# A change to a kernel

A Trainium2 kernel in Tile. Each change is traced through the code before it is run; then its result is given, and at the end why.

## The inputs

From the reference program:

~~~python
D_MODEL = 1024
BATCH = 1
SEQ = 256
DEPTH = 1
CHUNK = 64
Q_BLOCK = 2 * CHUNK
HEAD_DIM = 64
CONV_CH = 256
CONV_W = 3
SB_HEADS = 6
FOX_HEADS = 6
SB_DIM = SB_HEADS * HEAD_DIM
FOX_DIM = FOX_HEADS * HEAD_DIM
D_MIX = CONV_CH + SB_DIM + FOX_DIM
D_IN = 3 * CONV_CH + 3 * SB_DIM + 3 * FOX_DIM + FOX_HEADS
N_MOD = 6
N_EXPERTS = 32
TOP_K = 4
D_EXPERT = D_MODEL
SWIGLU_ALPHA = 1.702
SWIGLU_LIMIT = 7.0
EPS = 1e-6
DEPTH_2 = 2
CTX_LEN = 256
GRID_W = 64
NA_HEADS = 6
NA_WIN_ROWS = 8
NA_WIN_COLS = 16
GLA_HEADS = 4
GLA_DK = 32
GLA_DV = 64
GLA_RANK = 16
GLA_GATE_NORM = 16.0
GLA_CHUNK = 64
GQA_Q_HEADS = 6
GQA_KV_HEADS = 2
GQA_REP = GQA_Q_HEADS // GQA_KV_HEADS
Q_BLOCK_2 = 128
ROPE_THETA = 10000.0
ROPE_AXIS_PAIRS = HEAD_DIM // 4
FFN_HIDDEN = ((8 * D_MODEL + 3 * 256 - 1) // (3 * 256)) * 256
NA_W = NA_HEADS * HEAD_DIM
GLA_KW = GLA_HEADS * GLA_DK
GLA_VW = GLA_HEADS * GLA_DV
GQA_QW = GQA_Q_HEADS * HEAD_DIM
GQA_KVW = GQA_KV_HEADS * HEAD_DIM
LN_EPS = 1e-5
def setup_inputs(seed=0):
    out = dict(first_inputs(seed))
    for name, value in second_inputs(seed + 1).items():
        if name != "x":
            out[name + "_2"] = value
    return out
def setup_inputs(seed=0):
    import zlib
    import numpy as np
    out = dict(_drawn_inputs(seed))
    spreads = {}
    factors = {'sb_q_g': 5.863,
     'sb_k_g': 6.691,
     'fox_q_g': 6.221,
     'fox_k_g': 4.97,
     'router_b': 3.468,
     'b_mlp1': 8.0,
     'b_mlp2': 8.0,
     'ctx_2': 4.228,
     'b_ada_2': 5.556,
     'na_rpb_2': 64.0,
     'gla_wa2_2': 6.472,
     'gla_ba_2': 45.082,
     'gla_norm_w_2': 8.0,
     'gqa_qnorm_w_2': 8.0,
     'gqa_knorm_w_2': 8.0}
    for name, (base, spread) in spreads.items():
        noise = np.random.default_rng([zlib.crc32(name.encode()), seed]).standard_normal(out[name].shape)
        drawn = base * np.exp(spread * noise) if base else spread * noise
        out[name] = jnp.asarray(drawn.astype(out[name].dtype))
    for name, factor in factors.items():
        out[name] = (out[name] * factor).astype(out[name].dtype)
    return out
~~~

## The kernel

This version passes the check below. Parts that the changes do not touch are left out, as marked.

~~~python
import math
from itertools import chain
from contextlib import ExitStack
import numpy as np
import concourse.bass as bass
import concourse.tile as tile
from concourse import mybir
from concourse.masks import make_identity
from concourse._compat import with_exitstack
F32 = mybir.dt.float32
F32R = mybir.dt.float32r
I32 = mybir.dt.int32
# ... lines 13 to 16 left out
AX = mybir.AxisListType
PSUM = bass.MemoryType.PSUM
P = 128
T = 256
D = 1024
KC = 8
NE = 32
EPS = 1e-6
NEG = -1e30
RAWS = 5
SHARE = 2.0
# ... lines 28 to 34 stand in the diff
LN_EPS = 1e-5
ALPHA = 4.0 ** 0.25
GLA_SCALE = 32 ** -0.5
GLA_GATE_NORM = 16.0
class Weights:
    def __init__(self, nc, pool, name, width, raws, halves=0, ahead=2, pool_every=1 << 30, queue=None):
        self.nc, self.pool, self.name, self.width = nc, pool, name, width
        self.raws, self.halves, self.ahead, self.pool_every = raws, halves, ahead, pool_every
        self.queue = queue or nc.sync
        self.order, self.parts = [], {}
        self.used = self.loaded = self.cut = 0
    def plan(self, srcs, split=True, pieces=1):
        for src in srcs:
# ... lines 48 to 50 left out
            m = src.shape[-1] // pieces
            for h in range(pieces):
                self.order.append((src[:, h * m:(h + 1) * m], split))
    def take(self, held=0):
        nc, i = self.nc, self.used
        self.used += 1
        while self.loaded < min(len(self.order), i - held + self.raws):
            src, _ = self.order[self.loaded]
            if callable(src):
                src = src()
            n = src.shape[-1]
            t = self.pool.tile([P, self.width], F32, name=f"{self.name}_raw", bufs=self.raws)
            self.queue.dma_start(t[:, :n], src)
            self.parts[self.loaded] = t[:, :n]
            self.loaded += 1
        while self.cut < min(self.loaded, i + self.ahead):
            r = self.parts[self.cut]
            if self.order[self.cut][1]:
# ... lines 69 to 71 left out
                hi = self.pool.tile([P, self.width], F32R, name=f"{self.name}_hi", bufs=self.halves)[:, :n]
                lo = self.pool.tile([P, self.width], F32R, name=f"{self.name}_lo", bufs=self.halves)[:, :n]
# ... lines 74 to 80 left out
        keep = self.order, self.parts, self.used, self.loaded, self.cut
        self.order, self.parts, self.used, self.loaded, self.cut = [], {}, 0, 0, 0
# ... lines 83 to 86 left out
class Build:
    def __init__(self, ctx, tc, io):
# ... lines 89 to 92 left out
        self.const = ctx.enter_context(tc.tile_pool(name="const", bufs=1))
        self.constants()
    def constants(self):
        nc, p = self.nc, self.const
        nc.scalar.preload_act_table_set("natural_log_exp_and_others")
        ident = p.tile([P, P], F32, name="ident")
        make_identity(nc, ident)
        self.ident = ident
        ones = p.tile([P, P], F32, name="ones")
        nc.gpsimd.memset(ones, 1.0)
        self.ones = ones
# ... lines 104 to 109 left out
        nc.gpsimd.affine_select(tri_gt, ones, [[-1, P]], ALU.is_gt, 0.0, base=0, channel_multiplier=1)
        tri_le = p.tile([P, P], F32, name="tri_le")
        nc.gpsimd.affine_select(tri_le, ones, [[1, P]], ALU.is_ge, 0.0, base=0, channel_multiplier=-1)
        tri_lt = p.tile([P, P], F32, name="tri_lt")
        nc.gpsimd.affine_select(tri_lt, ones, [[1, P]], ALU.is_gt, 0.0, base=0, channel_multiplier=-1)
        self.tri_gt, self.tri_le, self.tri_lt = tri_gt, tri_le, tri_lt
        causal = p.tile([P, P], F32, name="causal")
        iota = p.tile([P, NE], F32, name="iota32")
        nc.gpsimd.iota(iota, [[1, NE]], base=0, channel_multiplier=0, allow_small_or_imprecise_dtypes=True)
        bsel = p.tile([P, NE], F32, name="bsel")
        nc.vector.tensor_reduce(bsel, ident.rearrange("p (j v) -> p v j", j=4), AX.X, ALU.add)
        tmp = causal[:, 0:NE]
        number = p.tile([P, 1], F32, name="number32")
        nc.vector.tensor_tensor(tmp, bsel, iota, op=ALU.mult)
        nc.vector.tensor_reduce(number, tmp, AX.X, ALU.add)
        self.iota, self.bsel, self.number = iota, bsel, number
# ... lines 126 to 135 left out
    def all(steps):
        for _ in steps:
            pass
    def split(self, hi, lo, src):
        self.nc.scalar.activation(hi, src, AF.Copy)
        self.nc.vector.tensor_tensor(lo, src, hi.bitcast(F32), op=ALU.subtract)
    def mm3(self, out, lhs, rhs, start, stop):
        nc = self.nc
        (lh, ll), (rh, rl) = lhs, rhs
# ... lines 145 to 152 stand in the diff
        nc.scalar.activation(out, out, AF.Exp, scale=-0.5)
    def sigmoid(self, out, x):
        nc = self.nc
        nc.scalar.activation(out, x, AF.Exp, scale=-1.0)
        nc.vector.tensor_scalar(out, out, 1e38, None, op0=ALU.min)
        nc.scalar.activation(out, out, AF.Ln, bias=1.0)
        nc.scalar.activation(out, out, AF.Exp, scale=-1.0)
    def silu_cols(self, c, n, tmp, pool, name):
        nc = self.nc
        e = tmp.tile([P, KC, n], F32, name=f"{name}_e")
        nc.scalar.activation(e, c, AF.Exp, scale=-1.0)
# ... lines 164 to 169 left out
    def ada(self, w, sc, nv, out, bias, pool, slabs, ones=()):
        nc = self.nc
        n = len(slabs)
        ps = self.bank()
        for i in range(n):
            k = 0
            while k < KC:
                part = w.take()
                for c in range(0, part.shape[-1], 512):
                    j = k % 4
                    nc.tensor.matmul(ps[32 * j:32 * j + 32], sc[:, k, 12 - nv * i:44 - nv * i], part[:, c:c + 512],
# ... lines 181 to 187 left out
        pt = self.bank()
# ... lines 189 to 196 left out
        for s in slabs:
            if s // 2 in ones:
                nc.gpsimd.tensor_scalar(out[:, :, s * 4:s * 4 + 4], out[:, :, s * 4:s * 4 + 4], 1.0, None, op0=ALU.add)
    def ada_by_hand(self, w, sc, out, bias, pool, s, one=False):
# ... lines 201 to 203 left out
        while k < KC:
            part = w.take()
            for c in range(0, part.shape[-1], 512):
                v = sc[:, k, 12:13]
                if k == 0:
                    nc.vector.tensor_scalar(acc, part[:, c:c + 512], v, None, op0=ALU.mult)
                else:
                    nc.vector.scalar_tensor_tensor(acc, part[:, c:c + 512], v, acc, op0=ALU.mult, op1=ALU.add)
                k += 1
        yield
        ps = self.bank()
        for j in range(4):
            nc.tensor.transpose(ps[:, j * P:(j + 1) * P], acc[:, j * P:(j + 1) * P], self.ident)
        z = out[:, 0, s * 4:s * 4 + 4]
        nc.vector.tensor_reduce(z, ps.rearrange("p (j q) -> p j q", j=4), AX.X, ALU.add)
        nc.vector.tensor_tensor(z, z, bias[:, s * 4:s * 4 + 4], op=ALU.add)
# ... lines 220 to 222 left out
    def headnorm(self, src, out, gains, p2, ps1, tag="ps"):
        nc = self.nc
        for j in range(0, len(src), 2):
            m = min(2, len(src) - j)
            sq = p2.tile([P, 2, T], F32, name="sq", bufs=1)
            for i in range(m):
                nc.scalar.activation(sq[:, i], src[j + i], AF.Square)
            pq = ps1.tile([P, 512], F32, name=tag)
            nc.tensor.matmul(pq[:, 0:m * T], self.blk, sq[:, 0:m], start=True, stop=True)
            nc.scalar.activation(sq[:, 0:m], pq[:, 0:m * T], AF.Ln, bias=self.eps, scale=1.0 / 64)
# ... lines 233 to 244 stand in the diff
            f.plan([io["w_ada_2"][l, s] for l, n in ((0, range(8, 12)), (1, range(4))) for s in n], False, 2)
            vec = p.tile([P, 105], F32, name="vec")
            nc.sync.dma_start(vec, io["vec1"])
            c, n1g, bada, qkg, ong, n2g, cw = (vec[:, 0:8], vec[:, 8:16], vec[:, 16:64], vec[:, 64:68],
                                               vec[:, 68:76], vec[:, 76:84], vec[:, 84:90])
            x = keep["x1"]
            nc.sync.dma_start(x, io["x"])
            rowb = p.tile([P, 38], F32, name="rowb")
            wflog = p.tile([P, KC, 6], F32, name="wflog")
            wr = p.tile([P, KC, NE], F32, name="wr")
            def load_rest():
                nc.sync.dma_start(rowb, io["rowb1"])
                nc.sync.dma_start(wflog, io["w_flog"])
                nc.sync.dma_start(wr, io["router_w"])
# ... lines 259 to 266 stand in the diff
            for k in range(KC):
                nc.scalar.activation(xn[:, k], x[:, k], AF.Square)
                nc.tensor.matmul(d, self.ones, xn[:, k], start=k == 0, stop=k == KC - 1)
            self.rstd(rs, d, D, self.eps)
            for k in range(0, KC, 2):
# ... lines 272 to 279 stand in the diff
                    next(one)
                    next(two)
# ... lines 282 to 304 stand in the diff
                    nc.vector.scalar_tensor_tensor(x[:, k], self.part(acc, k), mod[:, 0, 16 + k:17 + k], x[:, k], op0=ALU.mult, op1=ALU.add)
                    sq.append(p2.tile([P, T], F32, name="sq", bufs=3))
                    nc.scalar.activation(sq[k], x[:, k], AF.Square)
                    if k > 1:
# ... lines 309 to 341 stand in the diff
                        for i in range(4):
# ... lines 343 to 349 stand in the diff
        a1 = p.tile([P, 8], F32, name="a1v")
        nc.vector.scalar_tensor_tensor(a1, mod[:, 0, 8:16], 1.0, n1g, op0=ALU.add, op1=ALU.mult)
        zf = p.tile([P, 2, 6], F32, name="zf")
        pz = [ps.tile([P, 512], F32, name="ps")[:, 0:6] for _ in range(2)]
        def gates(full, k):
            for t in range(2):
                nc.tensor.matmul(pz[t], full[:, t * P:(t + 1) * P], wflog[:, k], start=k == 0, stop=k == KC - 1)
        self.all(self.modulated(xn, mod[:, 0, 0:8], a1, u, p2, gates))
        for t in range(2):
            nc.vector.tensor_tensor(zf[:, t], pz[t], rowb[:, 0:6], op=ALU.add)
        yT = xn
# ... lines 361 to 425 left out
            d = ps.tile([P, 512], F32, name="ps")
# ... lines 427 to 462 left out
    def stick(self, j, qT, kT, v, yT, p2, ps):
# ... lines 464 to 471 left out
            z = ps.tile([P, 512], F32, name="ps")[:, 0:384]
# ... lines 473 to 477 left out
        nc.scalar.activation(t, t, AF.Exp, scale=-1.0)
        nc.scalar.activation(t, t, AF.Ln, bias=1.0)
# ... lines 480 to 487 left out
        for h in range(2):
            rest = ps.tile([P, 512], F32, name="ps")
# ... lines 490 to 497 left out
        o = ps.tile([P, 512], F32, name="ps")
# ... lines 499 to 505 left out
    def fox(self, j, qT, kT, v, qr, kr, yT, p2, ps):
# ... lines 507 to 510 left out
        for h in range(2):
            r = slice(h * 64, h * 64 + 64)
            hd = 2 * j + h
            s = ps.tile([P, 512], F32, name="ps")
            for qc, lo, n in ((1, 0, T), (0, T, P)):
                d = s[:, lo:lo + n]
# ... lines 517 to 519 left out
                nc.tensor.matmul(d[:, n - P:n], self.ident, self.causal, start=False, stop=True)
            nc.vector.tensor_reduce(m[:, h, 0:1], s[:, 0:T], AX.X, ALU.max, negate=True)
            nc.vector.tensor_reduce(m[:, h, 1:2], s[:, T:384], AX.X, ALU.max, negate=True)
            for i, sl in enumerate((slice(0, T), slice(T, 384))):
                nc.scalar.activation(e[:, h, sl], s[:, sl], AF.Exp, bias=m[:, h, i:i + 1], accum_out=su[:, h, i:i + 1])
# ... lines 525 to 527 left out
        for h in range(2):
            for i, sl in enumerate((slice(0, T), slice(T, 384))):
                nc.vector.tensor_scalar(e[:, h, sl], e[:, h, sl], su[:, h, i:i + 1], None, op0=ALU.mult)
        yield 0.0
        for h in range(2):
            pt = ps.tile([P, 512], F32, name="ps")
            for c in range(3):
                nc.tensor.transpose(pt[:, c * P:(c + 1) * P], e[:, h, c * P:(c + 1) * P], self.ident)
            nc.scalar.activation(eT[:, h], pt[:, 0:384], AF.Copy)
        yield 0.4
        o = ps.tile([P, 512], F32, name="ps")
        for c, (a, b, i) in enumerate(((T, 384, 0), (0, P, 0), (P, T, 1))):
            for h in range(2):
                vc = slice((2 * j + h) * 64, (2 * j + h) * 64 + 64)
                nc.tensor.matmul(o[h * 64:h * 64 + 64, 0:P] if c == 0 else o[h * 64:h * 64 + 64, P:T], v[:, i, vc], eT[:, h, a:b],
                                 start=c < 2, stop=c != 1)
        nc.vector.tensor_copy(yT[:, 5 + j], o[:, 0:T])
# ... lines 545 to 576 stand in the diff
        nc.vector.tensor_scalar(slot, slot, -1.0, None, op0=ALU.add)
        nc.vector.reciprocal(s4, s4)
        for t in range(2):
# ... lines 580 to 607 stand in the diff
        for t in range(2):
            nc.tensor.transpose(pt[0:NE, T + t * P:T + (t + 1) * P], keep["gate"][:, t], self.ident)
        slotT = p.tile([NE, T], F32, name="slotT")
        nc.vector.tensor_copy(slotT, pt[0:NE, 0:T])
        nc.scalar.activation(gateT, pt[0:NE, T:512], AF.Copy)
        pt = ps.tile([P, 512], F32, name="m")
        for i, v in enumerate((slotT, gateT)):
            for t in range(2):
                nc.tensor.matmul(pt[:, 64 * i + t * NE:64 * i + (t + 1) * NE], v[:, t * P:(t + 1) * P], perm[0:NE], start=True, stop=True)
        slot, gate = keep["rslot"], keep["rgate"]
        nc.vector.tensor_copy(slot, pt[:, 0:64].rearrange("p (t e) -> p t e", t=2))
        nc.scalar.activation(gate, pt[:, 64:P].rearrange("p (t e) -> p t e", t=2), AF.Copy)
        val = p.tile([P, 2, 16, 6], F32R, name="val")
        tok = p.tile([P, 2, 16], F32, name="tok")
        nc.gpsimd.iota(tok, [[P, 2], [0, 16]], base=1, channel_multiplier=1, allow_small_or_imprecise_dtypes=True)
        for i in (0, 5):
            nc.gpsimd.tensor_copy(val[:, :, :, i], tok)
        for i, u0, u1, r0 in ((1, 0, 16, 0), (3, 0, 8, 24), (3, 8, 16, 16)):
            g, hi = gate[:, :, r0:r0 + u1 - u0], val[:, :, u0:u1, i]
            nc.scalar.activation(hi, g, AF.Copy)
# ... lines 628 to 663 stand in the diff
            number = p.tile([P, T], F32, name="number")
            nc.gpsimd.iota(number, [[1, T]], base=0, channel_multiplier=0, allow_small_or_imprecise_dtypes=True)
            gateT = p.tile([NE, T], F32, name="gateT")
            b2 = [p2.tile([NE, 512], F32, name="b2", tag="yl") for _ in range(2)]
            for hf in range(2):
# ... lines 669 to 677 stand in the diff
            Z = ((0, 64, 0), (64, 64, 0))
            units = [(X, (u, 24 + u)) for u in range(8)] + [(Y, (8 + u, 16 + u)) for u in range(8)]
            def weights(ids):
                at = lambda src, e, *i: (lambda: src[(bass.ds(e(), 1),) + i].rearrange("a p c -> p (a c)"))
                out = [at(io["w_mlp1"], e, c, h) for c in range(4) for h in range(2) for e in ids]
                return out + [at(io["w_mlp2"], e, j) for j in range(4) for e in ids]
            def expert(r):
                reg = []
                def get():
                    if not reg:
                        reg.append(nc.values_load(keep["ids"][0:1, r:r + 1], engines=[mybir.EngineType.SP], min_val=0, max_val=NE - 1))
                    return reg[0]
                return get
            def across(xs, out):
                pt = ps.tile([P, 512], F32, name="m")
                for i in range(4):
                    nc.tensor.transpose(pt[:, i * P:(i + 1) * P], xs[:, i * P:(i + 1) * P], self.ident)
                nc.scalar.activation(out, pt, AF.Copy)
            def held(kind, slots):
                rows = p2.tile([P, 2, P], F32R, name="rows")
                for t in range(2):
                    for lo, n, e in kind:
                        nc.vector.tensor_scalar(rows[:, t, lo:lo + n], keep["place"][:, lo - first0(kind, e):lo - first0(kind, e) + n],
                                                slots(t, e), None, op0=ALU.is_equal)
                return rows
            def first0(kind, e):
                return min(lo for lo, _, d in kind if d == e)
            def inward(rows):
                xT = p2.tile([P, KC, P], F32, name="xT", bufs=1)
                for h in range(2):
                    pt = ps.tile([P, 512], F32, name="m")
                    for i in range(4):
                        c = slice((4 * h + i) * P, (4 * h + i + 1) * P)
                        for t in range(2):
                            for z in range(2):
                                nc.tensor.matmul(pt[:, i * P:(i + 1) * P], keep["h2"][z][:, t, c], rows[:, t], start=t + z == 0, stop=t + z == 2)
# ... lines 714 to 755 left out
                    nc.vector.scalar_tensor_tensor(x[:, k + i], d[:, i * T:(i + 1) * T], keep["gate2"][:, k + i:k + i + 1], x[:, k + i],
                                                   op0=ALU.mult, op1=ALU.add)
# ... lines 758 to 783 left out
            def unit(kind, n, xT, bl, behind=None, ahead=None):
                aT = p2.tile([P, KC, P], F32, name="aT", bufs=1)
                waiting = None
                for b in range(2):
                    u = []
                    for v in range(2):
# ... lines 790 to 792 left out
                        if waiting is not None and v == 0:
# ... lines 794 to 841 left out
            most = nc.values_load(keep["most"][0:1, 0:1], min_val=0, max_val=T)
            with tc.tile_pool(name="past", bufs=1) as pf, tc.If(most > 0):
                ctr = pf.tile([P, 1], F32, name="ctr")
                nc.vector.memset(ctr, 0.0)
                ids = pf.tile([P, NE], F32, name="idsf")
                nc.gpsimd.iota(ids, [[1, NE]], base=0, channel_multiplier=0, allow_small_or_imprecise_dtypes=True)
                place = pf.tile([P, 2, P], F32, name="placef")
# ... lines 849 to 851 left out
                cap = pf.tile([P, NE], F32, name="capf")
# ... lines 853 to 855 left out
                    nc.vector.tensor_tensor(keep["rslot"][:, t], keep["rslot"][:, t], cap, op=ALU.subtract)
                with tc.For_i(0, NE, 1) as i:
# ... lines 858 to 862 left out
                        nc.vector.tensor_tensor(both[:, t], keep["rslot"][:, t], one, op=ALU.mult)
                        nc.vector.tensor_tensor(both[:, 2 + t], keep["rgate"][:, t], one, op=ALU.mult)
# ... lines 865 to 869 left out
                    for v in range(2):
                        with tc.If(past > v * P):
                            after = w.apart(weights([lambda: expert_id]))
                            rows = pf.tile([P, 2, P], F32, name="rowsf")
                            held_r = pf.tile([P, 2, P], F32R, name="rowsr")
                            val = pf.tile([P, 2, 2], F32, name="valf")
                            pt = ps.tile([P, 512], F32, name="m")
# ... lines 877 to 882 left out
                            lg = pf.tile([P, 2], F32, name="lgf")
# ... lines 884 to 913 left out
        for n, shape in (("vec2", [P, 16 + 96 + 6 + 64]), ("ba_rows", [P, 2, 2 * P]), ("wa2", [32, 2, 2 * P]),
                         ("rot", [P, P]), ("cs", [P, 2, T]), ("tri64", [P, 2, 2 * P])):
# ... lines 916 to 928 left out
    def ada2(self, w, l, slabs, pool):
        nv, out, bias = self.mod2_args(l)
        return self.ada(w, self.sc2, nv, out, bias, pool, slabs, (1, 4))
    def modulated(self, x, shift, scale, u, p2, also=None, normed=None):
        nc = self.nc
        uh, ul = u
        if normed:
            row, centre = normed
# ... lines 937 to 952 left out
    def weave(self, gens, fill=None, share=0.0):
# ... lines 954 to 1002 left out
    def projections(self, l, s, u, o, w, p2, ps, tag, full, done):
# ... lines 1004 to 1010 left out
        def to(out, scale=1.0):
# ... lines 1012 to 1016 left out
        def rotated(*srcs):
            for t in srcs if s == 0 else ():
                pr = ps.tile([P, 512], F32, name=tag)
                nc.tensor.matmul(pr[:, 0:T], c2["rot"], t, start=True, stop=True)
                tmp = p2.tile([P, T], F32, name="rope")
# ... lines 1022 to 1043 left out
        nc.scalar.activation(lt, lt, AF.Exp, scale=-1.0)
        nc.scalar.activation(lt, lt, AF.Ln, bias=1.0)
# ... lines 1046 to 1089 left out
    def attend(self, units, yh, yl, p2, ps, tag):
        nc = self.nc
        live, bias = {}, {}
        def ahead(n):
            if n < len(units) and units[n]["bias"] is not None:
                bias[n] = p2.tile([P, 2, T], F32, name="bias")
                nc.sync.dma_start(bias[n], units[n]["bias"])
        ahead(0)
        for n in range(len(units) + 2):
# ... lines 1099 to 1119 left out
            if 0 <= n - 1 < len(units):
# ... lines 1121 to 1126 left out
                for h in range(2):
                    pt = ps.tile([P, 512], F32, name=tag)
# ... lines 1129 to 1144 left out
    def part(acc, k):
        return acc[k // 2][:, k % 2 * T:(k % 2 + 1) * T] if isinstance(acc, list) else acc[:, k]
    def columns(self, acc, y, ks, first, last, w, ps, tag, after=None):
# ... lines 1148 to 1174 left out
        def sums(z, k, last=False):
# ... lines 1176 to 1210 left out
    def affine(self, mod, i, l, which, p):
        nc = self.nc
        shift, scale = mod[:, 24 * i:24 * i + 8], mod[:, 24 * i + 8:24 * i + 16]
# ... lines 1214 to 1219 left out
    def ffn(self, u, w, acc, p, p2, ps, tag, after=None, beside=None):
# ... lines 1221 to 1223 left out
        for j in range(FC):
# ... lines 1225 to 1238 left out
            hh = p.tile([P, T], F32R, name="hh", bufs=4)
            hl = p.tile([P, T], F32R, name="hl", bufs=4)
# ... lines 1241 to 1250 left out
    def context(self, w, ps, tag, saved):
        nc, tc, io = self.nc, self.tc, self.io
        one = lambda n: tc.tile_pool(name=n, bufs=1, side="right")
        two = lambda n: tc.tile_pool(name=n, bufs=2, side="right")
# ... lines 1255 to 1283 left out
        mod = [m[:, 1] for m in self.mod2]
# ... lines 1285 to 1319 left out
    def latent(self, w, x, saved, out, ps, tag):
        nc, tc, io = self.nc, self.tc, self.io
        one = lambda n: tc.tile_pool(name=n, bufs=1)
        two = lambda n: tc.tile_pool(name=n, bufs=2)
        with one("l1") as p, two("l2") as p2:
            def halves(*names):
                return [p.tile([P, KC, T], F32R, name=n) for n in names]
            for l in range(2):
                mod = self.mod2[l][:, 0]
# ... lines 1329 to 1345 left out
                with one("lf") as pf, two("lf2") as pf2:
                    rest = iter(())
                    if l == 0:
                        g = Weights(nc, pf, "g", 2048, 4)
                        g.plan([io["w_ada_2"][1, s] for s in range(4, 12)], False, 2)
                        _, m, bias = self.mod2_args(1)
                        rest = chain(*(self.ada_by_hand(g, self.sc2, m, bias, pf2, s, s // 2 == 4) for s in range(4, 12)))
# ... lines 1353 to 1373 left out
    def gla_states(self, o, p2, ps, tag):
# ... lines 1375 to 1387 left out
        pk = ps.tile([P, 512], F32, name=tag)
# ... lines 1389 to 1402 left out
    def gla(self, l, s, o, kv, yh, yl, p, p2, ps, tag, done):
# ... lines 1404 to 1433 left out
        for n in range(7):
# ... lines 1435 to 1440 left out
            rb, rc = bc(Bv[:, :, 0, m - 1:m]), bc(Cv[:, :, 1, 0:1])
# ... lines 1442 to 1448 left out
            mask = c2["levels"][:, n:n + 1].to_broadcast([P, 2, P])
# ... lines 1450 to 1475 left out
        nc.scalar.activation(sg, sg, AF.Exp, scale=-1.0)
        nc.scalar.activation(sg, sg, AF.Ln, bias=1.0)
# ... lines 1478 to 1483 left out
        for c in range(2):
            for j in range(2):
                for h in (2 * c, 2 * c + 1):
                    d = po[c][h % 2 * 64:h % 2 * 64 + 64, j * P:(j + 1) * P]
                    hv = slice(h * 64, h * 64 + 64)
                    nc.tensor.matmul(d, glv[:, j, hv], AT[:, 0, j, h], start=True, stop=False)
                    nc.tensor.matmul(d, glv[:, 1 - j, hv], AT[:, 1, 1 - j, h], start=False, stop=s == 1)
                    if s == 0:
                        r = slice(h * 32, h * 32 + 32)
# ... lines 1493 to 1500 left out
    def along(self, c):
        self.credit += c
        while self.credit > 0:
            d = next(self.side, None)
            if d is None:
                self.credit = -1e9
            else:
                self.credit -= d
    def last(self, x, w, saved, out):
        w.queue, w.pool_every = self.nc.sync, POOLX
        with self.tc.tile_pool(name="lps", bufs=8, space=PSUM) as ps:
            self.bank = lambda: ps.tile([P, 512], F32, name="ps")
            self.latent(w, x, saved, out, ps, "ps")
@with_exitstack
def tile_model(ctx, tc, io, out):
    b = Build(ctx, tc, io)
    nc, p = tc.nc, b.const
    x = p.tile([P, KC, T], F32, name="x1")
    saved = [{}, {}]
# ... lines 1520 to 1537 stand in the diff
def cols(v):
    v = np.asarray(v)
    return np.ascontiguousarray(v.reshape(-1, P).T)
def kmajor(w):
    n, m = w.shape
    return np.ascontiguousarray(w.reshape(n // P, P, m).transpose(1, 0, 2).reshape(P, -1))
def lay1(i):
# ... lines 1545 to 1561 left out
    wa = np.asarray(i["w_ada"])[0]
    o["w_ada"] = np.stack([kmajor(wa[:, s * 512:(s + 1) * 512]) for s in range(12)])
    wo = np.asarray(i["w_out"])[0].reshape(KC, P, D)[[*MIXED]]
    o["w_out"] = np.ascontiguousarray(wo.reshape(4, 2, P, D).transpose(0, 2, 1, 3)).reshape(4, P, 2048)
    return o
def laym(i):
# ... lines 1568 to 1570 left out
    w2 = np.asarray(i["w_mlp2"])[0].reshape(NE, 4, 2, P, D).transpose(0, 1, 3, 2, 4)
# ... lines 1572 to 1576 left out
def lay2(i):
# ... lines 1578 to 1587 left out
    wa = np.zeros((32, 2, 2, P), np.float32)
# ... lines 1589 to 1603 left out
    rows = [*range(0, 640), *(640 + h for h in ga)]
# ... lines 1605 to 1609 left out
    wa = np.asarray(i["w_ada_2"])
# ... lines 1611 to 1640 left out
def kernel(**inputs):
# ... lines 1642 to 1646 left out
    io = {n: nc.dram_tensor(f"in_{n}", a.shape, mybir.dt.from_np(a.dtype), kind="ExternalInput").ap() for n, a in arrays.items()}
# ... lines 1648 to 1652 left out
~~~

## The check

Each version is built for the chip and then run in the instruction-level simulator with its race detector on. The run must end, and the outputs must be finite and agree with the reference within bounds. A version can fail by a data race, a semaphore race, a deadlock, NaN or inf, wrong values, a read of memory that it has not written, or a refusal by the build. The simulator fills memory that was never written with NaN and refuses most reads of bytes that still belong to an earlier tile. Tile gives a tile its slot at its first write; tiles of one tag take their slots in the order in which the code first writes them, while other ready work may be reordered; a deadlock over slots is found when the kernel is built.

## Change 1, to the kernel above

~~~diff
--- before.py
+++ after.py
@@ -28,7 +28,7 @@
 FILL = 0.9
 POOLA = 3
 POOLX = 2
-AHEAD = 0, 0, 0
+MORE = 0
 CAPS = ((0, 8), 96), ((8, 24), 64), ((24, 32), 32)
 FC = 22
 MIXED = 2, 3, 4, 5, 0, 1, 6, 7
@@ -145,8 +145,8 @@
         nc.tensor.matmul(out, lh, rh, start=start, stop=False)
         nc.tensor.matmul(out, lh, rl, start=False, stop=False)
         nc.tensor.matmul(out, ll, rh, start=False, stop=stop)
-    def times(self, out, x, row, op=ALU.mult):
-        self.nc.vector.tensor_tensor(out, x, row.rearrange("p (o t) -> p o t", o=1).to_broadcast(x.shape), op=op)
+    def times(self, out, x, row, op=ALU.mult, engine=None):
+        (engine or self.nc.vector).tensor_tensor(out, x, row.rearrange("p (o t) -> p o t", o=1).to_broadcast(x.shape), op=op)
     def rstd(self, out, ssq, n, eps):
         nc = self.nc
         nc.scalar.activation(out, ssq, AF.Ln, bias=eps, scale=1.0 / n)
@@ -233,12 +233,10 @@
             nc.scalar.activation(sq[:, 0:m], sq[:, 0:m], AF.Exp, scale=-0.5)
             for i in range(m):
                 nc.vector.scalar_tensor_tensor(out[j + i], src[j + i], gains(j + i), sq[:, i], op0=ALU.mult, op1=ALU.mult)
-    def block1(self, keep, w, pc, late):
+    def block1(self, keep, w, pc, pf):
         nc, tc, io = self.nc, self.tc, self.io
-        slabs = ExitStack()
-        pf = slabs.enter_context(tc.tile_pool(name="fw", bufs=2, side="right"))
         with tc.tile_pool(name="a1", bufs=1) as p, tc.tile_pool(name="aps", bufs=6, space=PSUM) as ps:
-            f = Weights(nc, pf, "f", 2048, 4)
+            f = self.f = Weights(nc, pf, "f", 2048, 4)
             f.plan([io["w_ada"][s] for s in range(4)], False, 2)
             for s in range(8):
                 f.plan([io["w_ada"][4 + s], io["w_ada_2"][0, s]], False, 2)
@@ -259,8 +257,7 @@
                 self.block2_constants(pc, p)
             sc = self.silu_cols(c.rearrange("p (k n) -> p k n", n=1), 1, p, p, "sc")
             mod = p.tile([P, 1, 48], F32, name="mod")
-            u = [p.tile([P, KC, T], F32R, name=n) for n in ("hh", "hl")]
-            hh, hl = u
+            u = hh, hl = keep["u"]
             xn = p.tile([P, KC, T], F32, name="xn")
             rs = p.tile([P, T], F32, name="rs")
             d = ps.tile([P, 512], F32, name="ps")[:, 0:T]
@@ -272,8 +269,8 @@
                 self.times(xn[:, k:k + 2], x[:, k:k + 2], rs)
             self.all(self.ada(f, sc, 1, mod, bada, pf, range(4)))
             load_rest()
+            two = chain(*(self.ada2(f, l, r, pf) for l, r in ((0, range(6)), (0, range(6, 12)), (1, range(4)))))
             def fill():
-                two = chain(*(self.ada2(f, 0, r, pf) for r in (range(6), range(6, 12))))
                 last = None
                 for s in range(4, 12):
                     one = self.ada_by_hand(f, sc, mod, bada, pf, s)
@@ -282,23 +279,33 @@
                     if last:
                         self.all(last)
                     last = one
+                    if s == 11:
+                        self.all(last)
                     yield 11.8
-                self.all(last)
                 for _ in two:
                     yield 5.9
-                for _ in self.ada2(f, 1, range(4), pf):
-                    yield 5.9
             fill = fill()
-            def more(n=1):
-                for _ in range(n):
-                    if next(fill, None) is None:
-                        break
             with tc.tile_pool(name="ai", bufs=1) as pi, tc.tile_pool(name="ai2", bufs=2) as p2:
                 self.mixed(x, xn, u, w, mod, n1g, qkg, ong, cw, rowb, wflog, fill, pi, p2, ps)
             with tc.tile_pool(name="at", bufs=1) as pt, tc.tile_pool(name="at2", bufs=2) as p2:
+                while f.used < 40:
+                    next(fill)
+                shift, scale = mod[:, 0, 24:32], mod[:, 0, 32:40]
                 a2 = pt.tile([P, 8], F32, name="a2v")
-                nc.vector.scalar_tensor_tensor(a2, mod[:, 0, 32:40], 1.0, n2g, op0=ALU.add, op1=ALU.mult)
+                nc.vector.scalar_tensor_tensor(a2, scale, 1.0, n2g, op0=ALU.add, op1=ALU.mult)
+                nc.vector.tensor_copy(keep["gate2"], mod[:, 0, 40:48])
+                each = lambda v: v.rearrange("p (k o) -> p k o", o=1).to_broadcast([P, KC, NE])
+                wa = pt.tile([P, KC, NE], F32, name="wra")
+                nc.gpsimd.tensor_tensor(wa, wr, each(shift), op=ALU.mult)
+                part = pt.tile([P, NE], F32, name="rshift")
+                nc.vector.tensor_reduce(part, wa.rearrange("p k e -> p e k"), AX.X, ALU.add)
+                const = pt.tile([P, NE], F32, name="rconst")
+                d = self.bank()
+                nc.tensor.matmul(d[:, 0:NE], self.ones, part, start=True, stop=True)
+                nc.vector.tensor_tensor(const, d[:, 0:NE], rowb[:, 6:38], op=ALU.add)
+                nc.gpsimd.tensor_tensor(wa, wr, each(a2), op=ALU.mult)
                 acc = [ps.tile([P, 512], F32, name="ps") for _ in range(4)]
+                pl = [ps.tile([P, 512], F32, name="ps")[:, 0:NE] for _ in range(2)]
                 d = self.bank()[:, 0:T]
                 sq = []
                 def residual(k):
@@ -309,33 +316,37 @@
                         summed(k - 2)
                 def summed(k):
                     nc.tensor.matmul(d, self.ones, sq[k], start=k == 0, stop=k == KC - 1)
+                    for t in range(2) if k < KC - 1 else ():
+                        routed(k, t)
+                def routed(k, t):
+                    nc.tensor.matmul(pl[t], x[:, k, t * P:(t + 1) * P], wa[:, k], start=k == 0, stop=k == KC - 1)
                 for g in range(4):
                     self.all(self.columns(acc, lambda k: (hh[:, k], hl[:, k]), MIXED[2 * g:2 * g + 2], MIXED[0], MIXED[-1], w, ps, "ps", residual if g == 3 else None))
                     if g < 3:
-                        more()
+                        for _ in range(MORE):
+                            next(fill, None)
                 for k in (KC - 2, KC - 1):
                     summed(k)
-                more(1 << 30)
-                slabs.close()
-                h2p = late.enter_context(tc.tile_pool(name="h2", bufs=1, side="right"))
-                keep["h2"] = [h2p.tile([P, 2, D], F32R, name=n) for n in ("h2h", "h2l")]
+                for t in range(2):
+                    routed(KC - 1, t)
                 w.queue, w.pool_every = nc.scalar, 1
-                self.along(AHEAD[0])
                 self.rstd(rs, d, D, self.eps)
+                h2 = xn
+                for k in range(0, KC, 2):
+                    self.times(h2[:, k:k + 2], x[:, k:k + 2], rs, engine=nc.gpsimd)
+                pr = [ps.tile([P, 512], F32, name="ps") for _ in range(2)]
                 lg = pt.tile([P, 2, NE], F32, name="lg")
-                pl = [ps.tile([P, 512], F32, name="ps")[:, 0:NE] for _ in range(2)]
-                h2 = xn
+                for t in range(2):
+                    nc.tensor.transpose(pr[t][:, 0:P], rs[:, t * P:(t + 1) * P], self.ident)
+                rc = pt.tile([P, 2], F32, name="rs_col")
+                for t in range(2):
+                    nc.vector.tensor_copy(rc[:, t:t + 1], pr[t][:, 0:1])
+                    nc.vector.scalar_tensor_tensor(lg[:, t], pl[t], rc[:, t:t + 1], const, op0=ALU.mult, op1=ALU.add)
+                places = self.route(lg, keep, pt, ps)
+                next(places)
                 for k in range(KC):
-                    if k % 2 == 0:
-                        self.times(h2[:, k:k + 2], x[:, k:k + 2], rs)
-                    nc.vector.tensor_scalar(h2[:, k], h2[:, k], a2[:, k:k + 1], mod[:, 0, 24 + k:25 + k], op0=ALU.mult, op1=ALU.add)
-                    for t in range(2):
-                        nc.tensor.matmul(pl[t], h2[:, k, t * P:(t + 1) * P], wr[:, k], start=k == 0, stop=k == KC - 1)
-                for t in range(2):
-                    nc.vector.tensor_tensor(lg[:, t], pl[t], rowb[:, 6:38], op=ALU.add)
-                nc.vector.tensor_copy(keep["gate2"], mod[:, 0, 40:48])
-                self.along(AHEAD[1])
-                self.route(lg, keep, pt, ps)
+                    nc.scalar.activation(h2[:, k], h2[:, k], AF.Identity, bias=shift[:, k:k + 1], scale=a2[:, k:k + 1])
+                self.all(places)
                 for g in range(2):
                     for t in range(2):
                         d = ps.tile([P, 512], F32, name="ps")
@@ -343,7 +354,7 @@
                             nc.tensor.transpose(d[:, i * P:(i + 1) * P], h2[:, 4 * g + i, t * P:(t + 1) * P], self.ident)
                         c = slice(g * 512, (g + 1) * 512)
                         self.split(keep["h2"][0][:, t, c], keep["h2"][1][:, t, c], d)
-                self.along(AHEAD[2])
+        return fill
     def mixed(self, x, xn, u, w, mod, n1g, qkg, ong, cw, rowb, wflog, fill, p, p2, ps):
         nc = self.nc
         hh, hl = u
@@ -545,32 +556,59 @@
         yield 0.8
     def route(self, lg, keep, p, ps1):
         nc = self.nc
+        iota, bsel, number = self.iota, self.bsel, self.number
         top = p.tile([P, 2, 8], F32, name="top")
         idx = p.tile([P, 2, 8], U32, name="idx")
         idf = p.tile([P, 2, 8, 1], F32, name="idf")
-        e4 = p.tile([P, 2, 4, 1], F32, name="e4")
-        s4 = p.tile([P, 2], F32, name="s4")
-        nm = p.tile([P, 2], F32, name="nm")
         oh = p.tile([P, 2, 4, NE], F32, name="oh")
         mask = p.tile([P, 2, NE], F32, name="mask")
-        gate, slot = keep["gate"], keep["slot"]
         for t in range(2):
             nc.vector.max(top[:, t], lg[:, t])
             nc.vector.max_index(idx[:, t], top[:, t], lg[:, t])
         nc.vector.tensor_copy(idf[:, :, :, 0], idx)
-        each = self.iota.rearrange("p (o e) -> p o e", o=1).to_broadcast([P, 4, NE])
+        each = iota.rearrange("p (o e) -> p o e", o=1).to_broadcast([P, 4, NE])
         for t in range(2):
             nc.vector.tensor_tensor(oh[:, t], each, idf[:, t, 0:4].to_broadcast([P, 4, NE]), op=ALU.is_equal)
         nc.vector.tensor_reduce(mask, oh.rearrange("p t i e -> p t e i"), AX.X, ALU.add)
         ps = ps1.tile([P, 512], F32, name="ps")
-        nc.tensor.matmul(ps[:, 64:96], self.ones, mask[:, 0], start=True, stop=False)
-        nc.tensor.matmul(ps[:, 64:96], self.ones, mask[:, 1], start=False, stop=True)
+        nc.tensor.matmul(ps[:, 0:NE], self.ones, mask[:, 0], start=True, stop=False)
+        nc.tensor.matmul(ps[:, 0:NE], self.ones, mask[:, 1], start=False, stop=True)
+        cnt = p.tile([P, NE], F32, name="cnt")
+        nc.vector.tensor_copy(cnt, ps[:, 0:NE])
+        tmp = p.tile([P, 2, NE], F32, name="rk_t")
+        own = p.tile([P, 1], F32, name="rk_o")
+        nc.vector.tensor_tensor(tmp[:, 0], bsel, cnt, op=ALU.mult)
+        nc.vector.tensor_reduce(own, tmp[:, 0], AX.X, ALU.add)
+        nc.vector.tensor_scalar(tmp[:, 0], cnt, own, None, op0=ALU.is_equal)
+        nc.vector.scalar_tensor_tensor(tmp[:, 0], iota, number, tmp[:, 0], op0=ALU.is_lt, op1=ALU.mult)
+        nc.vector.tensor_scalar(tmp[:, 1], cnt, own, None, op0=ALU.is_gt)
+        rank = p.tile([P, 1], F32, name="rk_r")
+        nc.vector.tensor_reduce(rank, tmp, AX.XY, ALU.add)
+        perm = keep["perm"]
+        nc.vector.tensor_scalar(perm, iota, rank, None, op0=ALU.is_equal)
+        pt = ps1.tile([P, 512], F32, name="ps")
+        nc.tensor.matmul(pt[0:1, 0:NE], number[0:NE], perm[0:NE], start=True, stop=True)
+        nc.tensor.matmul(pt[0:1, NE:2 * NE], own[0:NE], perm[0:NE], start=True, stop=True)
+        nc.vector.tensor_copy(keep["ids"], pt[0:1, 0:NE])
+        yield
+        cap = p.tile([P, NE], F32, name="cap")
+        for (lo, hi), n in CAPS:
+            nc.gpsimd.memset(cap[:, lo:hi], float(n))
+        nc.vector.tensor_tensor(tmp[0:1, 0], pt[0:1, NE:2 * NE], cap[0:1], op=ALU.subtract)
+        nc.vector.tensor_scalar(tmp[0:1, 0], tmp[0:1, 0], 0.0, None, op0=ALU.max)
+        nc.vector.tensor_copy(keep["over"], tmp[0:1, 0])
+        nc.vector.tensor_reduce(tmp[0:1, 1, 0:1], tmp[0:1, 0], AX.X, ALU.max)
+        nc.vector.tensor_copy(keep["most"], tmp[0:1, 1, 0:1])
+        ps = ps1.tile([P, 512], F32, name="ps")
         nc.tensor.matmul(ps[:, 0:NE], self.tri_lt, mask[:, 0], start=True, stop=True)
         nc.tensor.matmul(ps[:, NE:2 * NE], self.ones, mask[:, 0], start=True, stop=False)
         nc.tensor.matmul(ps[:, NE:2 * NE], self.tri_lt, mask[:, 1], start=False, stop=True)
-        nc.vector.tensor_copy(keep["cnt"], ps[:, 64:96])
+        e4 = p.tile([P, 2, 4, 1], F32, name="e4")
+        s4 = p.tile([P, 2], F32, name="s4")
+        nm = p.tile([P, 2], F32, name="nm")
+        gate, slot = keep["gate"], keep["slot"]
         for t in range(2):
-            nc.gpsimd.tensor_scalar(nm[:, t:t + 1], top[:, t, 0:1], -1.0, None, op0=ALU.mult)
+            nc.vector.tensor_scalar(nm[:, t:t + 1], top[:, t, 0:1], -1.0, None, op0=ALU.mult)
             nc.scalar.activation(e4[:, t, :, 0], top[:, t, 0:4], AF.Exp, bias=nm[:, t:t + 1], accum_out=s4[:, t:t + 1])
         nc.vector.tensor_tensor(slot, ps[:, 0:2 * NE].rearrange("p (t e) -> p t e", t=2), mask, op=ALU.mult)
         nc.vector.tensor_tensor(slot, slot, mask, op=ALU.add)
@@ -580,28 +618,9 @@
             nc.vector.tensor_scalar(e4[:, t, :, 0], e4[:, t, :, 0], s4[:, t:t + 1], None, op0=ALU.mult)
             nc.vector.tensor_tensor(oh[:, t], oh[:, t], e4[:, t].to_broadcast([P, 4, NE]), op=ALU.mult)
         nc.vector.tensor_reduce(gate, oh.rearrange("p t i e -> p t e i"), AX.X, ALU.add)
-    def ranked(self, keep, perm, gateT, p, ps):
-        nc = self.nc
-        iota, bsel, number = self.iota, self.bsel, self.number
-        cnt = keep["cnt"]
-        tmp = p.tile([P, 2, NE], F32, name="rk_t")
-        own = p.tile([P, 1], F32, name="rk_o")
-        nc.vector.tensor_tensor(tmp[:, 0], bsel, cnt, op=ALU.mult)
-        nc.vector.tensor_reduce(own, tmp[:, 0], AX.X, ALU.add)
-        nc.vector.tensor_scalar(tmp[:, 0], cnt, own, None, op0=ALU.is_equal)
-        nc.vector.scalar_tensor_tensor(tmp[:, 0], iota, number, tmp[:, 0], op0=ALU.is_lt, op1=ALU.mult)
-        nc.vector.tensor_scalar(tmp[:, 1], cnt, own, None, op0=ALU.is_gt)
-        rank = p.tile([P, 1], F32, name="rk_r")
-        nc.vector.tensor_reduce(rank, tmp, AX.XY, ALU.add)
-        nc.vector.tensor_scalar(perm, iota, rank, None, op0=ALU.is_equal)
-        pt = ps.tile([P, 512], F32, name="m")
-        nc.tensor.matmul(pt[0:1, 0:NE], number[0:NE], perm[0:NE], start=True, stop=True)
-        nc.tensor.matmul(pt[0:1, NE:2 * NE], own[0:NE], perm[0:NE], start=True, stop=True)
-        nc.vector.tensor_copy(keep["ids"], pt[0:1, 0:NE])
-        cap = p.tile([P, NE], F32, name="cap")
-        for (lo, hi), n in CAPS:
-            nc.gpsimd.memset(cap[:, lo:hi], float(n))
-        nc.vector.tensor_tensor(tmp[0:1, 0], pt[0:1, NE:2 * NE], cap[0:1], op=ALU.subtract)
+    def ranked(self, keep, gateT, p, ps):
+        nc = self.nc
+        perm = keep["perm"]
         pt = ps.tile([P, 512], F32, name="m")
         for t in range(2):
             nc.tensor.transpose(pt[0:NE, t * P:(t + 1) * P], keep["slot"][:, t], self.ident)
@@ -628,36 +647,31 @@
             nc.gpsimd.tensor_tensor(val[:, :, u0:u1, i + 1], g, hi.bitcast(F32), op=ALU.subtract)
         yield
         lists, gates = keep["lists"], keep["gates"]
-        for u0 in (0, 8):
+        for u0 in (0, 4, 8, 12):
             pt = ps.tile([P, 512], F32, name="m")
-            h = slice(u0, u0 + 8)
-            rows = p.tile([P, 2, 8, P], F32R, name="rows8")
-            for lo, n, r0 in ((0, 96, 0), (96, 32, 24)) if u0 == 0 else ((0, 64, 8), (64, 64, 16)):
+            h = slice(u0, u0 + 4)
+            rows = p.tile([P, 2, 4, P], F32R, name="rows4")
+            n = 96 if u0 < 8 else 64
+            for lo, m, r0 in ((0, n, u0), (n, P - n, (24 if u0 < 8 else 8) + u0)):
                 for t in range(2):
-                    nc.vector.tensor_tensor(rows[:, t, :, lo:lo + n],
-                                            keep["place"][:, 0:n].rearrange("p (o n) -> p o n", o=1).to_broadcast([P, 8, n]),
-                                            slot[:, t, r0:r0 + 8].rearrange("p (u o) -> p u o", o=1).to_broadcast([P, 8, n]), op=ALU.is_equal)
-            for u in range(8):
+                    nc.vector.tensor_tensor(rows[:, t, :, lo:lo + m],
+                                            keep["place"][:, 0:m].rearrange("p (o n) -> p o n", o=1).to_broadcast([P, 4, m]),
+                                            slot[:, t, r0:r0 + 4].rearrange("p (u o) -> p u o", o=1).to_broadcast([P, 4, m]), op=ALU.is_equal)
+            for u in range(4):
                 for t in range(2):
                     nc.tensor.matmul(pt[:, 8 * u:8 * u + 6], rows[:, t, u], val[:, t, u0 + u], start=t == 0, stop=t == 1)
-            v = pt[:, 0:64].rearrange("p (u n) -> p u n", n=8)
+            v = pt[:, 0:32].rearrange("p (u n) -> p u n", n=8)
             nc.vector.tensor_scalar(lists[:, h], v[:, :, 0], -1.0, None, op0=ALU.add)
-            n = 64 if u0 else 96
-            low = p.tile([P, 8], F32, name="low", bufs=2)
+            low = p.tile([P, 4], F32, name="low", bufs=2)
             for lo, hi, i in ((0, n, 1), (n, P, 3)):
                 nc.vector.tensor_copy(low[lo:hi], v[lo:hi, :, i + 1])
                 nc.vector.tensor_tensor(gates[lo:hi, h], v[lo:hi, :, i], low[lo:hi], op=ALU.add)
-        nc.vector.tensor_scalar(tmp[0:1, 0], tmp[0:1, 0], 0.0, None, op0=ALU.max)
-        nc.vector.tensor_copy(keep["over"], tmp[0:1, 0])
-        nc.vector.tensor_reduce(tmp[0:1, 1, 0:1], tmp[0:1, 0], AX.X, ALU.max)
-        nc.vector.tensor_copy(keep["most"], tmp[0:1, 1, 0:1])
     def experts(self, keep):
         nc, tc, io = self.nc, self.tc, self.io
         with tc.tile_pool(name="m1", bufs=1) as p, tc.tile_pool(name="m2", bufs=2) as p2, \
              tc.tile_pool(name="mps", bufs=2, space=PSUM) as ps, tc.tile_pool(name="mw", bufs=2) as pw:
             w = Weights(nc, pw, "m", 2048, RAWS)
-            for n, shape, dt in (("rslot", [P, 2, NE], F32), ("rgate", [P, 2, NE], F32), ("ids", [1, NE], I32), ("over", [1, NE], I32),
-                                 ("most", [1, 1], I32), ("lists", [P, 16], F32), ("gates", [P, 16], F32), ("place", [P, P], F32)):
+            for n, shape, dt in (("rslot", [P, 2, NE], F32), ("rgate", [P, 2, NE], F32), ("lists", [P, 16], F32), ("gates", [P, 16], F32), ("place", [P, P], F32)):
                 keep[n] = p.tile(shape, dt, name=n)
             x = keep["x1"]
             nc.gpsimd.iota(keep["place"], [[1, P]], base=0, channel_multiplier=0, allow_small_or_imprecise_dtypes=True)
@@ -669,9 +683,9 @@
                 nc.scalar.dma_start(b2[hf], io["b_mlp2"][:, hf * 512:(hf + 1) * 512])
             b1h = p.tile([P, 512], F32R, name="b1h")
             b1l = p.tile([P, 512], F32R, name="b1l")
-            perm = p.tile([P, NE], F32, name="permk")
+            perm = keep["perm"]
             pr = tc.tile_pool(name="rk", bufs=1)
-            rank = self.ranked(keep, perm, gateT, pr.__enter__(), ps)
+            rank = self.ranked(keep, gateT, pr.__enter__(), ps)
             next(rank)
             X = ((0, 64, 0), (64, 32, 0), (96, 32, 1))
             Y = ((0, 64, 0), (64, 64, 1))
@@ -1520,18 +1534,28 @@
     with tc.tile_pool(name="b2c", bufs=1) as pc:
         with tc.tile_pool(name="keep", bufs=1) as pk:
             keep = {"x1": x}
-            for n, shape in (("cnt", [P, NE]), ("gate2", [P, 8]), ("gate", [P, 2, NE]), ("slot", [P, 2, NE])):
-                keep[n] = pk.tile(shape, F32, name=n)
+            for n, shape, dt in (("perm", [P, NE], F32), ("gate2", [P, 8], F32), ("gate", [P, 2, NE], F32), ("slot", [P, 2, NE], F32),
+                                 ("ids", [1, NE], I32), ("over", [1, NE], I32), ("most", [1, 1], I32)):
+                keep[n] = pk.tile(shape, dt, name=n)
             with tc.tile_pool(name="w2", bufs=2) as pw:
                 w = Weights(nc, pw, "w", 1024, 4, 4, ahead=3, pool_every=POOLA)
                 w.plan([io["w_in"][i] for i in range(12)], True, 2)
                 w.plan([io["w_out"][s] for s in range(4)], True, 2)
                 for l, full in ((0, True), (1, False), (0, True), (1, True)):
                     b.plan2(w, l, full)
-                with tc.tile_pool(name="cps", bufs=2, space=PSUM) as ps, ExitStack() as late:
+                with tc.tile_pool(name="cps", bufs=2, space=PSUM) as ps, tc.tile_pool(name="hp", bufs=1) as ph:
                     b.bank = lambda: ps.tile([P, 512], F32, name="c")
-                    b.side, b.credit = b.context(w, ps, "c", saved), 0.0
-                    b.block1(keep, w, pc, late)
+                    keep["u"] = [ph.tile([P, KC, T], F32R, name=n) for n in ("hh", "hl")]
+                    keep["h2"] = [z.rearrange("p (t k) c -> p t (k c)", t=2) for z in keep["u"]]
+                    def side():
+                        with tc.tile_pool(name="fw", bufs=2, side="right") as pf:
+                            rest = b.block1(keep, w, pc, pf)
+                            yield 0.0
+                            b.f.queue = nc.scalar
+                            yield from rest
+                        yield from b.context(w, ps, "c", saved)
+                    b.side, b.credit = side(), 0.0
+                    next(b.side)
                     for step in b.experts(keep):
                         b.along(SHARE if step is None else 1e9)
                 b.last(x, w, saved, out)
~~~

### Trace

1. Diff in order.
- `AHEAD` becomes `MORE = 0`; `times` gains `engine`.
- `block1` takes `pf` ("fw", right side) from its caller. `hh, hl` move from "a1" to pool "hp".
- `two` becomes one chain of three `ada2` calls, `self.all(last)` moves before the yield of s=11, and `fill` is returned.
- The router uses `wa`, `part`, `const`, `rc`, `pr`, with `pl` accumulating during the residual. `h2` is scaled on GpSimd and ScalarE.
- `route` becomes a generator that also does the ranking and writes perm, ids, over, most. `ranked` loses that part, and `rows8` becomes `rows4`.
- `keep["h2"]` becomes a view of `keep["u"]`. The generator `side()` runs block1, the remaining fill, then `context`.

2. Does `while f.used < 40` stop at the right place? The first `ada` takes 4 slabs × 2 pieces = 8. Each trip s takes 2 for `ada_by_hand` and, by the plan order, 2 for `ada2`: s=4 gives 12, s=7 gives 24, s=11 gives 40. At s=11 `self.all(last)` now runs before the yield, so the tails of slabs 4 to 11 are traced when the loop stops. `shift`, `scale` and `mod[:, 0, 40:48]` are therefore written before `a2`, `wa` and `gate2` read them. The exact yields of `ada` are in lines left out; the plan (one slab per yield) agrees.

3. What does the fill touch after "a1" closes? The rest is `for _ in two`: slabs 8 to 11 of layer 0 and 0 to 3 of layer 1, 16 pieces, total 56, which matches the plan. It reads `self.sc2` and the values of `mod2_args`. `latent` uses the same names long after block 1, so they do not sit in "a1". `sc`, `bada` and `mod` belong to `ada_by_hand` only, which is finished. Raw pieces and temporaries come from `pf`, still open inside `side()`.

4. Can the "c" banks (2 slots) block? At s=10 `two` finishes its first call: its accumulator plus `pt`, both then released, and slab 6 starts a new accumulator. That one stays held through the rest of block1. The other slot serves tails, then the `d` of `const` (read by one add), then the `d` of the sums, read by `rstd`. `MORE` is 0, so no fill tail asks for a third while the sums are open. Afterwards the next tail has its `pt`. No cycle.

5. The "ps" tag has 6 slots: `acc` 4 plus `pl` 2 fills all of them. Does anything else ask meanwhile? `pl` is first written by `routed(0, t)` from `residual(2)`, after `residual(0)` and `residual(1)` have read `acc[0]`. `pr` comes after every residual, so the `acc` slots are free. `columns` receives `ps`, and its body is left out; whether it allocates with a list `acc` is not visible. `acc` was already a list there, and any such tile would have two free slots until `pl` is written.

6. Accumulation into `pl`. `residual(k)` for k=2..7 calls `summed(0..5)`, and the loop after adds 6 and 7. `routed` runs for 0..6 inside, and `routed(7)` last, so start is at 0 and stop at 7. Each `pl[t]` has its own bank, so neither clears the other's bits; the sum group `d` lies in another bank again. `x[:, k]` is already updated when routed.

7. Is the formula kept? The old logit is Σ(x·rs·a2 + shift)·wr + b. The new one is rs·Σx·(a2·wr) + Σshift·wr + b. `part` sums over k per partition, and the ones matmul sums over 128 partitions into every row. `rs` is equal on every partition, so column 0 of its transpose is rs for token t·128+p. The first `wa` is read by the `part` reduction before the second write, an order Tile keeps through the tile's accesses. The fp32 rounding differs slightly; a changed top-4 choice would need a near tie.

8. Engine legality. The GpSimd operands `wr`, `each(...)`, `x` and `rs` are all in SBUF. `nc.vector.scalar_tensor_tensor` has one PSUM tensor (`pl[t]`) and SBUF `const`, within the one-PSUM-input limit. `AF.Identity` takes [P,1] bias and scale; the Trainium skill's ScalarE page places identity in every table set, so the preloaded set serves.

9. The alias. `[P, 8, 256]` as `(t k) c -> t (k c)` with t=2 gives k=4 and 4·256=1024 = D, contiguous. The splits overwrite `hh` and `hl` on ScalarE and VectorE while TensorE was their last reader. Could they start early? They are the same tiles, so the accesses overlap and Tile gives write-after-read waits. In data terms too, the splits read `h2`, which needs `rs`, which needs every residual. All 8·256 columns are covered: t 0..1, g 0..1, 512 each. `inward` reads afterwards.

10. `route`. cnt, own, rank and perm are written before `ids`. `pt` is held across the yield and its columns 32..63 are read by the subtract. `number[0:NE]` and `own[0:NE]` have K=32, M=1. The second matmul's start clears bits, not the finished first columns. `top`, `mask` and `oh` survive in "at". `self.all(places)` finishes gate, slot, over and most before block1 ends. Their tiles are in "keep", opened outside, so `values_load` in `experts` reads written bytes. `ranked` keeps no printed use of `tmp`, `own` or `cnt`.

11. `rows4`. u0=0: n=96, ranks 0..3 and 24..27. u0=4: 4..7 and 28..31. u0=8: n=64, ranks 8..11 and 16..19. u0=12: 12..15 and 20..23. This is the old map cut in halves. Both segments fill 128 rows, `low` is [P,4], and `v` spans 32 columns with 6 of every 8 written and only indices 0..4 read.

12. Pools. "fw" sits on the right while "m1", "m2" and "mw" open on the left; it closes before the right-side pools of `context` open, so the right stack stays nested. During experts, 16 KiB of h2 moved from right to left. "fw" raws are 4 × 8 KiB = 32 KiB, beside the experts in place of context's pools, while `rows4` gives back 4 KiB. The whole total cannot be formed. `side` yields numbers only, and `next(b.side)` runs block1 up to `yield 0.0`.

13. Weighing. `context` needs `mod2`, and the remaining slabs that it reads are traced by `yield from rest` before it. The riskiest new access is the write of `keep["h2"]` over `hh`/`hl`, closed by the shared tiles and by `rs` depending on all residuals. What stays open is the space beside the experts and the unseen body of `columns`; no printed line shows either failing. The forecast is a pass.

Verdict before the run: it passes the check (chance of passing: 76 in 100).

### Result

The version passed the check.

## Why change 1 passed

A near version read memory that it had not written, or went out of bounds:

~~~text
RuntimeError: Attempt to read data for sbuf tensor mod_139 (id: 34) accessed memory that's partially uninitialized
~~~

From that version to this one:

~~~diff
--- before.py
+++ after.py
@@ -280,6 +280,7 @@
                         self.all(last)
                     last = one
+                    if s == 11:
+                        self.all(last)
                     yield 11.8
-                self.all(last)
                 for _ in two:
                     yield 5.9
~~~

The easiest place to break is the stop of the modulation fill. `while f.used < 40` asks only for a count of weight pieces, not for its end. The first `ada` takes 8 pieces, and each of the eight trips s=4 to 11 takes 4 (two by hand, two by `ada2`), so the count reaches 40 inside trip s=11. The generator is then suspended at `yield 11.8`.

The tail of `ada_by_hand` writes `z = out[:, 0, s * 4:s * 4 + 4]`, and each trip finishes only the slab before it. Slab 11, columns 44 to 47 of `mod`, is therefore finished only because `if s == 11:` runs `self.all(last)` before that yield. Next, `nc.vector.tensor_copy(keep["gate2"], mod[:, 0, 40:48])` reads those columns.

The near version has `self.all(last)` after the loop, beyond the yield. The router's code is then issued with slab 11's tail still missing. Its message names `mod_139` as partially uninitialized. It does not name the reader; the `gate2` copy is the likely one, since `shift` and `scale` cover only columns 24 to 39, which slabs 6 to 9 have filled. The deciding rule is the checker's: most reads of bytes never written are refused, as the one here was. The order of writes comes from the code.

On a chip. No chip run of this version is shown, and a pass in the simulator leaves that open.

The trace in hindsight. The forecast was right. Step 2 decided it: it counted 12, 24 and 40 pieces and named the moved `self.all(last)` as what completes slabs 4 to 11 before `gate2` is read. It did not work out that columns 44 to 47 alone hang on it.

Step 3 is false in "`sc`, `bada` and `mod` belong to `ada_by_hand` only": `self.ada(f, sc, 1, mod, bada, pf, range(4))` uses all three, though it is finished too.

Steps 2 and 4 rested on left-out lines of `ada` for one slab per yield, step 5 on the body of `columns`, and step 12's "`side` yields numbers only" on the body of `context`. The pass settles, for this build, the open doubts about space and the slots of `ps`.

To carry over. When a generator is stopped by a resource count instead of being drained, find the exact yield where it stops and check that the deferred tail of the last item is issued before the first read of its columns.
